# A change to a kernel

A Trainium2 kernel in raw Bass. Each change is traced through the code before it is run; then its result is given, and at the end why.

## The inputs

From the reference program:

~~~python
D_MODEL = 2048
BATCH = 1
SEQ = 256
DEPTH = 2
CHUNK = 64
Q_BLOCK = 128
FOX_HEAD_DIM = 128
FOX_HEADS = D_MODEL // (2 * FOX_HEAD_DIM)
FOX_WIDTH = FOX_HEADS * FOX_HEAD_DIM
CONV_CHANNELS = D_MODEL - FOX_WIDTH
CONV_WIDTH = 31
IN0_WIDTH = 3 * FOX_WIDTH + FOX_HEADS + 2 * CONV_CHANNELS
GDN_HEAD_DIM = 128
GDN_QK_HEADS = D_MODEL // GDN_HEAD_DIM
GDN_V_HEADS = 2 * GDN_QK_HEADS
GDN_QK_WIDTH = GDN_QK_HEADS * GDN_HEAD_DIM
GDN_V_WIDTH = GDN_V_HEADS * GDN_HEAD_DIM
GDN_QKV_WIDTH = 2 * GDN_QK_WIDTH + GDN_V_WIDTH
SHORT_CONV = 4
IN1_WIDTH = GDN_QKV_WIDTH + GDN_V_WIDTH + 2 * GDN_V_HEADS
D_FF = -(-8 * D_MODEL // (3 * 256)) * 256
N_EVEN = (DEPTH + 1) // 2
N_ODD = DEPTH // 2
NORM_EPS = 1e-6
kernel_name = "hybrid_fox_conformer_gdn_trunk"
~~~

The reference program's inputs, by name, type and shape:

~~~text
x: float32 [1, 256, 2048]
norm_mix0: float32 [1, 2048]
w_in0: float32 [1, 2048, 5128]
fgate_bias0: float32 [1, 8]
conv_w0: float32 [1, 31, 1024]
conv_b0: float32 [1, 1024]
conv_ln_g0: float32 [1, 1024]
conv_ln_b0: float32 [1, 1024]
w_out0: float32 [1, 2048, 2048]
norm_mix1: float32 [1, 2048]
w_in1: float32 [1, 2048, 12352]
short_conv1: float32 [1, 4, 8192]
a_log1: float32 [1, 32]
dt_bias1: float32 [1, 32]
o_norm1: float32 [1, 128]
w_out1: float32 [1, 4096, 2048]
norm_ffn: float32 [2, 2048]
w_gate: float32 [2, 2048, 5632]
w_up: float32 [2, 2048, 5632]
w_down: float32 [2, 5632, 2048]
final_norm: float32 [2048]
~~~

## The kernel

This version passes the check below. Parts that the changes do not touch are left out, as marked.

~~~python
import math
from contextlib import ExitStack
import concourse.bass as bass
from concourse import mybir
F32 = mybir.dt.float32
F32R = mybir.dt.float32r
BF16 = mybir.dt.bfloat16
ALU = mybir.AluOpType
ACT = mybir.ActivationFunctionType
AX = mybir.AxisListType
P = 128
T = 256
TT = T // P
D = 2048
KT = D // P
GW = 512
GM = GW // P
NCH = 4
# ... lines 19 to 22 left out
CT = 8
F_COL = 3 * 1024
GLU_COL = F_COL + HEADS0
QK_HEADS = 16
V_HEADS = 32
SETS = 4
SQ = QK_HEADS // SETS
SV = V_HEADS // SETS
# ... lines 31 to 33 left out
CB, LG, LB, ON, NVEC = 80, 88, 96, 104, 105
NORM_COL = (G_MIX0, G_FFN0, G_MIX1, G_FFN1, G_FINAL)
class Group:
    def __init__(self, w, col, rhs, kind, kc=4, row=0, step=0, at=0, norm=None):
        self.w, self.col, self.rhs, self.kind = w, col, rhs, kind
        self.kc, self.row, self.step, self.at, self.norm = kc, row, step, at, norm
class Segment:
# ... lines 41 to 49 stand in the diff
        self.G = s.first + len(s.groups) * i + b
    def count(self, base, which):
        return base + len(which) * self.i + which.index(self.b)
    @property
    def scaled(self):
        return self.count(self.s.scaled, self.s.scaled_of)
    @property
    def conv(self):
        return self.count(self.s.conv, self.s.conv_of)
    @property
    def silu(self):
        return self.count(self.s.silu, self.s.silu_of)
    @property
    def starts(self):
        return isinstance(self.i, int) and self.i == 0 and self.b == 0
def plan():
# ... lines 66 to 84 left out
    segs = [Segment("glu", 2, [Group("in0", GLU_COL, "x", "glu_val", step=GW, norm=0),
                               Group("in0", GLU_COL + 1024, "x", "glu_gate", step=GW)]),
            Segment("qkv", 2, [Group("in0", 1024 * n, "x", f"fox{n}", step=GW) for n in range(3)]),
            Segment("out0", 4, [Group("out0", 0, "h0", "resid", step=GW, norm=1)])]
    segs += ffn(0, 1)
    segs += [Segment("in1_first", 1, qkv(0)),
             Segment("in1", SETS - 1, z(0) + qkv(1), deltanet=True),
             Segment("in1_last", 1, z(SETS - 1) + [Group("out1", GW * n, "x", "resid", at=n) for n in range(4)],
                     deltanet=True),
             Segment("out1b", 4, [Group("out1", 0, "h0", "resid", row=2048, step=GW, norm=3)])]
    segs += ffn(1, 3)
    at = resid = pair = scaled = conv = silu = 0
    for n, s in enumerate(segs):
        s.first, s.scaled, s.conv, s.silu = at, scaled, conv, silu
        at += s.n * len(s.groups)
        scaled += s.n * len(s.scaled_of)
        conv += s.n * len(s.conv_of)
        silu += s.n * len(s.silu_of)
        s.next_kc = segs[n + 1].groups[0].kc if n + 1 < len(segs) else 0
        s.resid, s.pair = resid, pair
        resid += s.n * sum(g.kind == "resid" for g in s.groups)
        if s.groups[0].kind == "gate":
            pair += s.n
    return segs
def trunk(nc, x, norm_mix0, w_in0, fgate_bias0, conv_w0, conv_b0, conv_ln_g0, conv_ln_b0, w_out0,
# ... lines 110 to 117 left out
    seg_of = {}
# ... lines 119 to 122 left out
    with ctx:
# ... lines 124 to 128 left out
        def sb(name, shape, dt=F32, at=None):
            size = 2 if dt == BF16 else 4
            for s in shape[1:]:
                size *= s
            if at is None:
                at = region((size + 31) // 32 * 32)
            return nc.alloc_sbuf_tensor_at(name, shape, dt, offset=base + at)
        base = (nc.sbuf_base + 31) // 32 * 32
        raw = sb("raw", [P, NCH, 4, GW])
        w_hi = sb("w_hi", [P, 2, 4, GW], F32R)
        w_lo = sb("w_lo", [P, 2, 4, GW], F32R)
        x_at = region(KT * 2 * T * 4)
        xs = sb("xs", [P, KT, 2, T], F32R, at=x_at)
        h_at = region(2 * KT * 2 * T * 4)
# ... lines 143 to 147 left out
        ut = sb("ut", [P, GM, T])
        gt = sb("gt", [P, GM, T])
# ... lines 150 to 159 left out
        vec = sb("vec", [P, NVEC])
# ... lines 161 to 167 left out
        rstd_c = sb("rstd_c", [P, TT])
# ... lines 169 to 182 left out
        conv = sb("conv", [P, CT, T], at=xn_at)
# ... lines 184 to 190 left out
        wsm_s = sb("wsm_s", [P, KT, P], F32R, at=h1 + 20480)
        qk_in = sb("qk_in", [P, 2, SQ, T], at=h_at)
        ys = sb("ys", [P, SQ, T], at=h_at + 4096)
        vs = sb("vs", [P, SV, T], at=h_at + 8192)
        vb = sb("vb", [P, SV, TT, P], at=h_at + 8192)
        X = sb("X", [P, SV, TT, P], at=h_at + 16384)
        Lb = sb("Lb", [P, 1056], at=h_at + 16384)
# ... lines 198 to 203 stand in the diff
        L = sb("L", [P, SV, 3, P], at=h_at + 40960)
        os_ = sb("os", [P, SQ, 4, P], at=h_at + 40960)
        og_old = sb("og_old", [P, SV, T], at=h_at + 40960)
        I = sb("I", [P, SV, 3, P], at=h_at + 53248)
        qk_sq = sb("qk_sq", [P, 2, SQ, T], at=xn_at)
# ... lines 209 to 218 left out
        o_rs = sb("o_rs", [P, SQ, 4])
        assert top[0] <= 212800, top[0]
        ctx.enter_context(nc.sbuf_tensor("arena", [P, top[0] // 4], F32))
        acc = ctx.enter_context(nc.psum_tensor("acc", [P, GM, GW], F32))
        aux = [ctx.enter_context(nc.psum_tensor(f"aux{n}", [P, 512], F32)) for n in range(4)]
        def sem(name):
            return ctx.enter_context(nc.semaphore(name))
        raw_in = [sem(f"raw_in{n}") for n in range(NCH)]
        hi_ready, lo_ready, w_used = sem("hi_ready"), sem("lo_ready"), sem("w_used")
        acc_ready, tmp_ready, acc_free = sem("acc_ready"), sem("tmp_ready"), sem("acc_free")
        const_in, x_in, const_step, const_pe, const_cp = (sem(n) for n in
            ("const_in", "x_in", "const_step", "const_pe", "const_cp"))
        x_trans, x_copied = sem("x_trans"), sem("x_copied")
        resid_added, sq_made, sq_added = sem("resid_added"), sem("sq_made"), sem("sq_added")
        ss_ready, rms_ready, rstd_ready = sem("ss_ready"), sem("rms_ready"), sem("rstd_ready")
        xn_ready, xsh_ready, xs_ready = sem("xn_ready"), sem("xsh_ready"), sem("xs_ready")
        gate_silu, h_prod, h_hi, h_ready = sem("gate_silu"), sem("h_prod"), sem("h_hi"), sem("h_ready")
        wsm_in, wsm_hi, wsm_lo, wsm_mm = [sem(f"wsm_in{n}") for n in range(2)], sem("wsm_hi"), sem("wsm_lo"), sem("wsm_mm")
        sp_dve, sp_act = sem("sp_dve"), sem("sp_act")
        fox_pe0, fox_cp = sem("fox_pe0"), sem("fox_cp")
        glu_sig, glu_made, conv_step = sem("glu_sig"), sem("glu_made"), sem("conv_step")
        conv_start, conv_act, conv_pool = sem("conv_start"), sem("conv_act"), sem("conv_pool")
        ln_pe, ln_dve, ln_act = sem("ln_pe"), sem("ln_dve"), sem("ln_act")
        vt_pe, vt_act = sem("vt_pe"), sem("vt_act")
        fx_pe = [sem(f"fx_pe{p}") for p in range(2)]
        fx_dve = [sem(f"fx_dve{p}") for p in range(2)]
        fx_act = [sem(f"fx_act{p}") for p in range(2)]
        fx_pool = [sem(f"fx_pool{p}") for p in range(2)]
        gg_pe, gg_dve, gg_act = sem("gg_pe"), sem("gg_dve"), sem("gg_act")
        sc_step, conv_silu = sem("sc_step"), sem("conv_silu")
        l2_act, l2_pe, l2_dve = sem("l2_act"), sem("l2_pe"), sem("l2_dve")
# ... lines 250 to 255 stand in the diff
        pool_mark, act_mark = sem("pool_mark"), sem("act_mark")
        fg_tmp, fox_lf = sem("fg_tmp"), sem("fox_lf")
        og_saved, og_back, scaled = sem("og_saved"), sem("og_back"), sem("scaled")
        og_hi, og_ready, sq_zeroed = sem("og_hi"), sem("og_ready"), sem("sq_zeroed")
        y_made, y_pe, y_out, out_sent = sem("y_made"), sem("y_pe"), sem("y_out"), sem("out_sent")
        def rhs_of(g):
            return {"x": xs, "h0": hs[0], "h1": hs[1]}[g.rhs]
        def walk(eng, visit, peel_first=True):
            before = None
            for s in segs:
                last = len(s.groups) - 1
                def round_(i, before, end):
                    for b in range(last + 1):
# ... lines 269 to 271 left out
                        before = here
# ... lines 273 to 278 left out
                elif hi > lo:
                    with eng.Fori(lo, hi) as i:
                        round_(i, Place(s, i - 1, last) if peel_first else None, False)
                if hi < s.n and s.n > lo:
                    round_(s.n - 1, Place(s, s.n - 2, last), True)
                before = Place(s, s.n - 1, last)
# ... lines 285 to 290 stand in the diff
            return here.s.resid + (here.g.at if here.s.name == "in1_last" else here.i)
        def og_rows(j):
            return og_save[bass.ds(SV * P * j, SV * P), :].rearrange("(h p) t -> p h t", p=P)
        def upto(clock, n):
            while clock[0] < n:
                clock[0] += 1
                yield
        def all_heads(eng, sems, value):
            for a in range(SQ):
                eng.wait_ge(sems[a], value)
# ... lines 301 to 306 left out
        def tick(steps, n=1):
            for _ in range(n):
                next(steps[0], None)
        def is_first(G):
            return isinstance(G, int) and G == 0
        def sync_program(sp_e):
            sp_e.dma_start(stage[:], x.rearrange("o (t p) d -> p (o t) d", p=P)).then_inc(x_in, 16)
            def load(here, before, kc):
                g, G = here.g, here.G
# ... lines 316 to 329 left out
        def pool_program(pool):
            steps = [0]
# ... lines 332 to 363 left out
            def post(here):
                s, i, g, G = here.s, here.i, here.g, here.G
# ... lines 366 to 400 left out
            steps = [iter(())]
            def visit(here, before, kc):
                s, i, b, g = here.s, here.i, here.b, here.g
                if s.name == "out0" and here.starts:
                    fox_pool(pool)
                    before = None
# ... lines 407 to 426 left out
                if s.deltanet:
                    if b == 0:
                        steps[0] = gdn_pool(pool, set_of(here))
                    if s.name == "in1_last" and b == 2:
                        all_heads(pool, gd_pe, NP * (SETS - 1) + P_KQ)
                        pool.dma_start(qk_in[:].rearrange("p a b t -> p (a b) t"), og_rows(0)).then_inc(og_back, 16)
                    for c in range(NCH):
                        tick(steps, 6)
                        if s.name == "in1_last" and b == 2 and c == 0:
                            pool.wait_ge(og_ready, 2)
                            pool.dma_start(qk_in[:].rearrange("p a b t -> p (a b) t"), og_rows(1)).then_inc(og_back, 16)
# ... lines 438 to 443 left out
        def scalar_program(act):
            def split_hi(G, c, kc, h):
                act.wait_ge(raw_in[c], 16 * G + 16)
                if not (isinstance(G, int) and G == 0 and c < 2):
                    if c == 1:
                        act.wait_ge(acc_ready, 4 * G)
                    else:
                        act.wait_ge(w_used, 3 * G + (c - 1 if c else 0))
                k = slice(0, 2) if h == 0 else slice(2, kc)
                nc.scalar.activation(w_hi[:, c % 2, k], raw[:, c, k], ACT.Copy).then_inc(hi_ready, 1)
            def sums(G, m):
                act.wait_ge(acc_ready, 4 * G + m + 1)
# ... lines 456 to 461 stand in the diff
                    act.wait_ge(scaled, here.scaled + 1)
                    nc.scalar.activation(gt[:], gt[:], ACT.Silu).then_inc(gate_silu, 1)
                if g.kind == "glu_gate":
                    act.wait_ge(scaled, here.scaled + 1)
                    nc.scalar.activation(gt[:], gt[:], ACT.Sigmoid).then_inc(glu_sig, 1)
                if g.kind == "resid" and g.norm in (1, 2, 3):
# ... lines 468 to 470 left out
                    nc.scalar.activation(xs[:, bass.ds(4 * i, 4), 0, :], xn[:, 0], ACT.Copy).then_inc(xsh_ready, 1)
            def og_upper(c0, count, src):
                for c in range(c0, c0 + count):
                    k = 4 * (c % 4)
                    dst = xs if c < 4 else hs[0]
                    a = 4 * (c % 2)
                    nc.scalar.activation(dst[:, k:k + 4, 0, :], src[:, a:a + 4], ACT.Copy).then_inc(og_hi, 1)
# ... lines 478 to 498 left out
            nc.scalar.activation(bias[:], aux[3][:, 0:72], ACT.Copy).then_inc(const_cp, 1)
# ... lines 500 to 505 left out
            for c in range(4):
                act.wait_ge(xn_ready, c + 1)
                nc.scalar.activation(xs[:, 4 * c:4 * c + 4, 0, :], xn[:, c % 2], ACT.Copy).then_inc(xsh_ready, 1)
            split_hi(0, 0, 4, 0)
            split_hi(0, 0, 4, 1)
            steps = [iter(())]
            def visit(here, before, kc):
                s, i, b, g, G = here.s, here.i, here.b, here.g, here.G
                if s.name == "out0" and here.starts:
                    post(before)
                    before = None
                    ln_act_steps(act)
                    fox_act(act)
                if s.deltanet and b == 0:
                    steps[0] = gdn_act(act, set_of(here))
                qk_old = qk_in[:].rearrange("p a b t -> p (a b) t")
                if s.name == "in1_last" and b == 2:
                    act.wait_ge(og_back, 16)
                    act.wait_ge(acc_ready, 4 * G)
# ... lines 525 to 531 stand in the diff
                for c in range(NCH):
                    def split(h):
                        if c < NCH - 1:
                            split_hi(G, c + 1, g.kc, h)
                        elif kc:
                            split_hi(G + 1, 0, kc, h)
                    split(0)
# ... lines 539 to 544 left out
                    if c == 0 and before is not None:
                        post(before)
                    if here.starts and c == 1 and g.norm is not None and g.kind != "resid" and s.name in NORMED:
                        norm_act(act, g.norm)
                    narrow_act(act, here, c)
                    if s.name == "qkv":
                        conv_taps_act(act, 12 * i + 4 * b + c - 1)
# ... lines 552 to 559 stand in the diff
                        pass
            walk(act, visit)
            norm_act(act, 4)
            for k in range(KT // 2):
                act.wait_ge(y_pe, k + 1)
                for t in range(TT):
                    nc.scalar.activation(stage[:, t, k * T:(k + 1) * T], aux[(2 * k + t) % 4][:, 0:T], ACT.Copy)\
                        .then_inc(y_out, 1)
        def in_turn(steps, on, sum_, split):
            for n, m in enumerate((0, None, 1, None, 2, 3)):
                if on and n in (0, 1, 3, 4):
                    tick(steps)
                if m is not None:
                    sum_(m)
                if on and n in (2, 5):
                    tick(steps)
                if on and n == 1:
                    split(1)
        def act_apart(act):
# ... lines 579 to 603 stand in the diff
            nc.scalar.activation(rms_c[:], aux[0][:, T:T + TT], ACT.Sqrt, bias=eps[:, 0:1], scale=1.0 / D)\
                .then_inc(rms_ready, 1)
        def narrow_act(act, here, c):
            n = here.G - here.s.first
# ... lines 608 to 621 left out
        def small_act(act, which, n):
            act.wait_ge(wsm_in[which], 16)
            nc.scalar.activation(wsm_s[:, :, 0:n], wsm[:, :, 0:n], ACT.Copy).then_inc(wsm_hi, 1)
        def softplus_act(act, n):
            act.wait_ge(sp_dve, SPD * n + 3)
            nc.scalar.activation(sp[2][:], sp[1][:], ACT.Exp, scale=-1.0).then_inc(sp_act, 1)
# ... lines 628 to 649 left out
        def fox_act(act):
            for n in range(HEADS0 // 2):
# ... lines 652 to 657 left out
                for p in range(2):
                    act.wait_ge(fx_pe[p], FOX_TR(n))
                    nc.scalar.activation(pT[:, p], aux[2 * p + 1][:, 0:384], ACT.Copy).then_inc(fx_act[p], 1)
# ... lines 661 to 671 left out
        def gates_act2(act):
            act.wait_ge(gg_pe, 1)
            nc.scalar.activation(gate_c[:].rearrange("p t h -> p (t h)"), aux[1][:, 0:64], ACT.Copy).then_inc(gg_act, 1)
            nc.scalar.activation(gate_n[:, 0], aux[1][:, 0:32], ACT.Copy, scale=-1.0)
            nc.scalar.activation(gate_n[:, 2], aux[1][:, 32:64], ACT.Copy, scale=-1.0).then_inc(gg_act, 1)
            act.wait_ge(gg_pe, 2)
            nc.scalar.activation(tot_c[:], aux[3][0:V_HEADS, 2 * P:2 * P + 1], ACT.Copy)
            nc.scalar.activation(row_l[:, 0], aux[3][0:V_HEADS, 0:P], ACT.Copy)
            nc.scalar.activation(row_l[:, 2], aux[3][0:V_HEADS, P:2 * P], ACT.Copy)
            nc.scalar.activation(row_i[:, 0], aux[3][0:V_HEADS, 0:P], ACT.Copy)
            for n in (1, 2):
                last = nc.scalar.activation(row_i[:, n], aux[3][0:V_HEADS, P:2 * P], ACT.Copy)
            last.then_inc(gg_act, 1)
# ... lines 685 to 691 stand in the diff
            for n in range(4):
                q = n < 2
                nc.scalar.activation(qk_sq[:, n // 2, 2 * (n % 2):2 * (n % 2) + 2, :].rearrange("p a t -> p (a t)"),
                                     aux[n][:], ACT.Ln, bias=eps[:, 1:2] if q else eps[:, 0:1],
                                     scale=float(P) if q else 1.0).then_inc(l2_act, 1)
            act.wait_ge(l2_act, 6 * j + 5)
            nc.scalar.activation(qk_sq[:], qk_sq[:], ACT.Exp, scale=-0.5).then_inc(l2_act, 1)
            for h in range(SV):
# ... lines 700 to 705 left out
                if h % 2:
                    last.then_inc(gd_act[h // 2], 1)
            for h in range(SV):
# ... lines 709 to 714 left out
                if h % 2:
                    last.then_inc(gd_act[h // 2], 1)
# ... lines 717 to 727 left out
            for t, tk, need in ((0, 108, P_U0), (1, 116, P_V1)):
                for a in range(SQ):
                    yield from upto(clock, tk + a)
                    act.wait_ge(gd_pe[a], NP * j + need)
                    nc.scalar.activation(vb[:, 2 * a:2 * a + 2, t], aux[a][:, 0:2 * P].rearrange("p (b c) -> p b c", b=2),
                                         ACT.Copy).then_inc(gd_act[a], 1)
            for a in range(SQ):
                yield from upto(clock, 120 + a)
                act.wait_ge(gd_pe[a], NP * j + P_O)
                for q in range(4):
                    last = nc.scalar.activation(os_[:, a, q], aux[a][:, q * P:(q + 1) * P], ACT.Square,
# ... lines 739 to 748 stand in the diff
            act.wait_ge(gd_pe[a], NP * j + P_LT)
            nc.scalar.activation(L[:, 2 * a:2 * a + 2, 1], aux[a][:, 0:2 * P].rearrange("p (b c) -> p b c", b=2),
                                 ACT.Copy).then_inc(gd_act[a], 1)
        def y_copy(act, j, a, need):
            act.wait_ge(gd_pe[a], NP * j + need)
            if isinstance(j, int) and j == SETS - 1:
                act.wait_ge(og_ready, 4)
            nc.scalar.activation(ys[:, a], aux[a][:, 0:T], ACT.Copy).then_inc(gd_act[a], 1)
        def vector_program(dve):
            def split_lo(G, c, kc, h):
                dve.wait_ge(hi_ready, 8 * G + 2 * c + h + 1)
                k = slice(0, 2) if h == 0 else slice(2, kc)
                nc.vector.tensor_tensor(w_lo[:, c % 2, k], raw[:, c, k], w_hi[:, c % 2, k].bitcast(F32),
                                        ALU.subtract).then_inc(lo_ready, 1)
            def sums(here, m, dst):
                dve.wait_ge(tmp_ready, 4 * here.G + m + 1)
                nc.vector.tensor_tensor(dst, acc[:, m, 0:T], tmp[:, m % 2], ALU.add).then_inc(acc_free, 1)
            def fox_tiles(here):
                return (qT, kT, vT)[int(here.g.kind[3])][:, 4 * here.i:4 * here.i + 4]
            def room(here, before):
                s, i, b, kind = here.s, here.i, here.b, here.g.kind
                if kind == "resid":
                    if not (isinstance(here.i, int) and resid_no(here) == 0):
# ... lines 772 to 779 stand in the diff
                elif kind == "up":
                    if not (isinstance(i, int) and i + s.pair == 0):
                        dve.wait_ge(h_ready, s.pair + i)
                    dve.wait_ge(resid_added, 4 * s.resid)
                elif kind == "glu_val" and i:
# ... lines 785 to 792 stand in the diff
                    return fox_tiles(here)
                return gt[:] if kind in ("gate", "glu_gate") else ut[:]
            def gain_split(n, i):
                for k in range(4):
                    kt = 4 * i + k
                    last = nc.vector.tensor_scalar(xn[:, 0, k],
                                                   xT[:, bass.ds(kt, 1), :].rearrange("p a t -> p (a t)"),
                                                   vec[:, bass.ds(NORM_COL[n] + kt, 1)], None, ALU.mult)
                last.then_inc(xn_ready, 1)
                dve.wait_ge(xsh_ready, 4 * n + i + 1)
                nc.vector.tensor_tensor(xs[:, bass.ds(4 * i, 4), 1, :], xn[:, 0],
# ... lines 804 to 809 stand in the diff
                        dve.wait_ge(xs_ready, 4 * g.norm + here.i)
                        gain_split(g.norm, here.i)
                    return
                dve.wait_ge(acc_free, 4 * here.G + 4)
                dst = place(here)
                nc.vector.tensor_tensor(dst, dst, rstd[:].unsqueeze(1).to_broadcast([P, 4, T]), ALU.mult)\
                    .then_inc(scaled, 1)
            def og_lower(c0, count, src):
                for c in range(c0, c0 + count):
                    k, a = 4 * (c % 4), 4 * (c % 2)
                    dst = xs if c < 4 else hs[0]
# ... lines 821 to 823 left out
            def conv_step_of(here, q):
# ... lines 825 to 829 left out
                if s:
                    dve.wait_ge(sc_step, 2 * n0 + q - 1)
                else:
                    dve.wait_ge(scaled, here.scaled + 1)
# ... lines 834 to 857 left out
            steps = [iter(())]
            def visit(here, before, kc):
                s, i, b, g, G = here.s, here.i, here.b, here.g, here.G
                if s.name == "out0" and here.starts:
                    post(before)
                    before = None
# ... lines 864 to 874 left out
                for c in range(NCH):
                    def split(h):
# ... lines 877 to 880 left out
                    on = s.deltanet
# ... lines 882 to 895 left out
                    if c < NCH - 1:
                        for h in range(4):
                            q = 4 * c + h - 2
                            tick(steps, 1 if on else 0)
# ... lines 900 to 908 stand in the diff
            here = walk(dve, visit)
            R, i = resid_no(here), here.i
            dve.wait_ge(sq_added, 16 * 4 + 4 * i)
            for m in range(GM):
                row = xT[:, 4 * i + m]
                dve.wait_ge(acc_free, 4 * here.G + m + 1)
                nc.vector.tensor_tensor(row, row, ut[:, m], ALU.add).then_inc(resid_added, 1)
# ... lines 916 to 930 left out
        def first_lower(dve, c):
            dve.wait_ge(xsh_ready, c + 1)
            nc.vector.tensor_tensor(xs[:, 4 * c:4 * c + 4, 1, :], xn[:, c % 2],
                                    xs[:, 4 * c:4 * c + 4, 0, :].bitcast(F32), ALU.subtract).then_inc(xs_ready, 1)
# ... lines 935 to 964 left out
        def fox_gate_dve(dve):
# ... lines 966 to 969 left out
            steps = [1]
# ... lines 971 to 1002 left out
        def gates_dve1(dve):
# ... lines 1004 to 1010 left out
            steps = [SPD + 1]
# ... lines 1012 to 1049 left out
        def conv_taps_act(act, n):
            if n == 0:
                act.wait_ge(glu_made, 2)
            for k in range(2 * n + 1, min(2 * n + 3, CONV_W)) if n >= 0 else ():
                if k > 2:
                    act.wait_ge(conv_pool, k - 2)
                for m in range(CT - CONV_DVE):
                    ct = CONV_DVE + m
                    last = nc.scalar.activation(prod[:, k % 2, m], u_pad[:, ct, k:k + T], ACT.Copy,
                                                scale=conv_w[:, k, ct:ct + 1])
# ... lines 1060 to 1119 left out
        def gdn_dve(dve, j):
# ... lines 1121 to 1166 left out
            for a in range(SQ):
                yield from upto(clock, 94 + a)
                dve.wait_ge(gd_pe[a], NP * j + P_Z5)
                z = aux[a][:, T:2 * T].rearrange("p (q n) -> p q n", q=4)
                for r in range(2):
                    low, high = slice(64 * r, 64 * r + 32), slice(64 * r + 32, 64 * r + 64)
                    last = nc.vector.tensor_scalar(tiles(XT, a)[low, :, high], z[low, :, 32 * r:32 * r + 32], -1.0, None,
                                                   ALU.mult)
                last.then_inc(gd_dve[a], 1)
                dve.wait_ge(gd_dve[a], ND * j + D_X5T)
                for r in range(2):
                    low, high = slice(64 * r, 64 * r + 32), slice(64 * r + 32, 64 * r + 64)
                    last = nc.vector.transpose(tiles(X, a)[high, :, low], tiles(XT, a)[low, :, high])
                last.then_inc(gd_dve[a], 1)
            for a in range(SQ):
                yield from upto(clock, 104 + a)
                dve.wait_ge(gd_pe[a], NP * j + P_Z6)
                z = aux[a][:, T:2 * T].rearrange("p (q n) -> p q n", q=4)
                nc.vector.tensor_scalar(tiles(XT, a)[0:64, :, 64:P], z[0:64], -1.0, None, ALU.mult).then_inc(gd_dve[a], 1)
            for a in range(SQ):
                yield from upto(clock, 112 + a)
                dve.wait_ge(gd_pe[a], NP * j + P_P)
                v1 = vb[:, 2 * a:2 * a + 2, 1]
# ... lines 1190 to 1206 stand in the diff
            def link(ins):
                done[0] += 1
                ins.then_inc(inv_dve, 1)
# ... lines 1210 to 1230 left out
            def cols(m):
# ... lines 1232 to 1292 left out
            assert done[0] == N_SOLVE, done[0]
        def gdn_pool(pool, j):
            clock = [0]
# ... lines 1296 to 1302 stand in the diff
                pool.dma_start(dst[:].rearrange("p h n c -> p (h n c)"),
                               g_rows[src:src + 1, bass.ds(n * j, n)].to_broadcast([P, n])).then_inc(rows_in, 16)
            pool.memset(XT[:], 0.0).then_inc(gd_pool, 1)
# ... lines 1306 to 1319 left out
            for r in range(4):
                part = slice(32 * r, 32 * r + 32)
                for t in range(TT):
                    dst = l_diag[16 * r:16 * r + 16].rearrange("(h t) (i c) -> i h t c", t=TT, c=32)[:, :, t]
                    pool.dma_start(dst, L[part, :, 2 * t, part]).then_inc(ld_out, 16)
# ... lines 1325 to 1331 left out
            for q, (part, c0, c1) in enumerate(((0, 0, 256), (64, 256, 512), (0, 512, 1024))):
# ... lines 1333 to 1335 left out
            pool.wait_ge(gd_pool, NO * j + NO)
            apart(pool)
            for r in range(4):
# ... lines 1339 to 1346 stand in the diff
        def fox_pool(pool):
            for h in range(HEADS0):
                p, n = h % 2, h // 2
# ... lines 1350 to 1354 left out
        def tensor_program(pe):
# ... lines 1356 to 1379 left out
            def narrow(which, n):
                pe.wait_ge(wsm_lo, which + 1)
                for t in range(TT):
                    o = aux[3][:, 2 * n * t:2 * n * (t + 1)]
                    for k in range(KT):
                        fr = slice(t * P, (t + 1) * P)
                        mm(o, xs[:, k, 0, fr], wsm_s[:, k, 0:2 * n], start=k == 0, stop=k == KT - 1,
                           skip_group_check=True)
# ... lines 1388 to 1393 stand in the diff
            def visit(here, before, kc_):
                s, i, b, g, G = here.s, here.i, here.b, here.g, here.G
                r = rhs_of(g)
# ... lines 1397 to 1410 left out
                for c in range(NCH):
                    pe.wait_ge(hi_ready, 8 * G + 2 * c + 2)
# ... lines 1413 to 1418 left out
                    if s.name.startswith("down"):
                        pe.wait_ge(h_ready, DOWN_NEEDS(s, g))
                    if s.name == "out0" and c == 0:
# ... lines 1422 to 1427 stand in the diff
                        for n, (m, k) in enumerate((m, k) for m in rows for k in range(g.kc)):
                            if c == 0 and not low and k == 0:
                                if is_first(G):
                                    pe.wait_ge(x_copied, KT)
                                else:
                                    pe.wait_ge(acc_free, 4 * G + m - 3)
                            kk = g.kc * c + k
                            end = kk == NCH * g.kc - 1
                            cols = slice(m * P, (m + 1) * P)
                            if low:
                                last = mm(acc[:, m, T:2 * T], w_lo[:, c % 2, k, cols], r[:, kk, 0], start=False,
                                          stop=end, skip_group_check=True)
                                if c == NCH - 1 and k == g.kc - 1:
                                    last.then_inc(acc_ready, 1)
                                elif c < NCH - 1 and (m, k) == (GM - 1, g.kc - 1):
                                    last.then_inc(w_used, 1)
                            else:
                                mm(acc[:, m, :], w_hi[:, c % 2, k, cols], r[:, kk], start=kk == 0, stop=end,
                                   skip_group_check=True)
# ... lines 1447 to 1532 left out
        def gdn_pe(pe, mm, tr, j):
# ... lines 1534 to 1543 left out
            for a in range(SQ):
# ... lines 1545 to 1548 left out
                mm(aux[a][:, P:3 * P], k[:, fr(1)], k, start=True, stop=True).then_inc(gd_pe[a], 1)
# ... lines 1550 to 1554 left out
            for a in range(SQ):
                yield from upto(clock, 30 + 3 * a)
                pe.wait_ge(gd_dve[a], ND * j + D_I)
                for b in range(2):
                    last = tr(aux[a][:, fr(b)], L[:, 2 * a + b, 1], ident[:])
                last.then_inc(gd_pe[a], 1)
# ... lines 1561 to 1567 stand in the diff
                last.then_inc(gd_pe[a], 1)
            for a in range(SQ):
                yield from upto(clock, 88 + a)
                pe.wait_ge(inv_dve, N_INV * j + N_INV)
                pe.wait_ge(gd_dve[a], ND * j + D_VB)
# ... lines 1573 to 1577 left out
                last.then_inc(gd_pe[a], 1)
            for a in range(SQ):
                yield from upto(clock, 92 + a)
                pe.wait_ge(gd_act[a], NA * j + A_Y5)
                left_out(mm, a)
            for a in range(SQ):
                yield from upto(clock, 98 + a)
                pe.wait_ge(gd_dve[a], ND * j + D_X5)
# ... lines 1586 to 1589 left out
                last.then_inc(gd_pe[a], 1)
# ... lines 1591 to 1594 left out
            for a in range(SQ):
                yield from upto(clock, 106 + a)
                pe.wait_ge(gd_dve[a], ND * j + D_X6)
                for b in range(2):
                    last = mm(aux[a][:, fr(b)], XT[:, 2 * a + b, 0], vb[:, 2 * a + b, 0], start=True, stop=True)
                last.then_inc(gd_pe[a], 1)
            for a in range(SQ):
                yield from upto(clock, 110 + a)
                pe.wait_ge(gd_act[a], NA * j + A_V0)
                for b in range(2):
                    last = mm(aux[a][:, fr(2 + b)], L[:, 2 * a + b, 1], vb[:, 2 * a + b, 0], start=True, stop=True)
                last.then_inc(gd_pe[a], 1)
            for a in range(SQ):
                yield from upto(clock, 114 + a)
                pe.wait_ge(gd_dve[a], ND * j + D_R1)
                for b in range(2):
                    last = mm(aux[a][:, fr(b)], XT[:, 2 * a + b, 1], vb[:, 2 * a + b, 1], start=True, stop=True)
                last.then_inc(gd_pe[a], 1)
            for a in range(SQ):
                yield from upto(clock, 118 + a)
                pe.wait_ge(gd_act[a], NA * j + A_V1)
                for b in range(2):
                    h = 2 * a + b
                    mm(aux[a][:, fr(2 * b)], I[:, h, 0], vb[:, h, 0], start=True, stop=True)
                    mm(aux[a][:, fr(2 * b + 1)], I[:, h, 1], vb[:, h, 0], start=True, stop=False)
# ... lines 1620 to 1627 stand in the diff
        def scores(pe, mm, j, a):
            pe.wait_ge(gd_dve[a], ND * j + D_L)
            k, q = qk_in[:, 1, a], qk_in[:, 0, a]
            mm(aux[a][:, 0:2 * P], k[:, 0:P], q, start=True, stop=True)
            mm(aux[a][:, 2 * P:3 * P], k[:, P:2 * P], q[:, P:2 * P], start=True, stop=True).then_inc(gd_pe[a], 1)
        def left_out(mm, a):
# ... lines 1634 to 1638 left out
            last.then_inc(gd_pe[a], 1)
# ... lines 1640 to 1651 left out
            vector_program(eng)
        @block.tensor
        def _(eng):
# ... lines 1655 to 1660 stand in the diff
def FOX_S(n):
    return 3 * n if n else 1
def FOX_TR(n):
# ... lines 1664 to 1669 left out
    return 5 * n + 2
SPD = 12
N_CONST = 11
# ... lines 1673 to 1682 stand in the diff
N_INV = N_SOLVE + 4
N_TICKS = 7 + 1 + 3 + 3 + 1 + 1 + 8 + 1
_INS = ["x", "norm_mix0", "w_in0", "fgate_bias0", "conv_w0", "conv_b0", "conv_ln_g0", "conv_ln_b0", "w_out0",
        "norm_mix1", "w_in1", "short_conv1", "a_log1", "dt_bias1", "o_norm1", "w_out1",
        "norm_ffn", "w_gate", "w_up", "w_down", "final_norm"]
def kernel(**inputs):
# ... lines 1689 to 1700 left out
    l_diag = nc.dram_tensor("l_diag", (64, 1024), _mybir.dt.float32, kind="Internal").ap()
# ... lines 1702 to 1706 left out
~~~

## The check

Each version is built for the chip and then run in the instruction-level simulator with its race detector on. The run must end, and the outputs must be finite and agree with the reference within bounds. A version can fail by a data race, a semaphore race, a deadlock, NaN or inf, wrong values, a read of memory that it has not written, or a refusal by the build. The simulator fills memory that was never written with NaN and refuses most reads of bytes that still belong to an earlier tile.

## Change 1, to the kernel above

~~~diff
--- before.py
+++ after.py
@@ -41,9 +41,9 @@
     def __init__(self, name, n, groups, deltanet=False):
         self.name, self.n, self.groups = name, n, groups
         self.deltanet = deltanet
-        self.scaled_of = [b for b, g in enumerate(groups) if g.kind != "resid"]
+        self.scaled_of = [b for b, g in enumerate(groups) if g.kind != "resid" and g.kind[:5] != "gdn_z"]
         self.conv_of = [b for b, g in enumerate(groups) if g.kind[:5] in ("gdn_q", "gdn_k", "gdn_v")]
-        self.silu_of = [b for b, g in enumerate(groups) if g.kind.startswith("gdn")]
+        self.silu_of = self.conv_of
 class Place:
     def __init__(self, s, i, b):
         self.s, self.i, self.b, self.g = s, i, b, s.groups[b]
@@ -198,6 +198,7 @@
         prod8 = sb("prod8", [P, 2, 512], at=h_at + 20480)
         XT = sb("XT", [P, SV, TT, P], at=h_at + 24576)
         zs = sb("zs", [P, SV, T], at=h_at + 32768)
+        zt = sb("zt", [P, SQ, 4, P], at=h_at + 32768)
         row_l = sb("row_l", [V_HEADS, 3, P], at=h_at + 32768)
         row_i = sb("row_i", [V_HEADS, 3, P], at=h_at + 32768 + 1536)
         tot_c = sb("tot_c", [V_HEADS, 1], at=h_at + 32768 + 3072)
@@ -250,6 +251,7 @@
         gd_pe = [sem(f"gd_pe{a}") for a in range(SQ)]
         gd_dve = [sem(f"gd_dve{a}") for a in range(SQ)]
         gd_act = [sem(f"gd_act{a}") for a in range(SQ)]
+        o_scaled = sem("o_scaled")
         gd_pool, inv_dve, rms_o = sem("gd_pool"), sem("inv_dve"), sem("rms_o")
         rows_out, rows_in = sem("rows_out"), sem("rows_in")
         ld_out, ld_in, xd_out, xd_in = sem("ld_out"), sem("ld_in"), sem("xd_out"), sem("xd_in")
@@ -285,6 +287,8 @@
             return before
         def apart(pool):
             pool.sem_inc(pool_mark, 1)
+        def is_z(g):
+            return g.kind[:5] == "gdn_z"
         def set_of(here):
             return here.i if here.s.name == "in1" else SETS - 1
         def resid_no(here):
@@ -456,6 +460,19 @@
                 if not (is_first(G) and m < 2):
                     act.wait_ge(acc_free, 4 * G + m - 1)
                 nc.scalar.activation(tmp[:, m % 2], acc[:, m, T:2 * T], ACT.Copy).then_inc(tmp_ready, 1)
+            def gates(here, m):
+                if m % 2:
+                    t, z = m // 2, int(here.g.kind[5])
+                    act.wait_ge(acc_ready, 4 * here.G + 2 * t + 2)
+                    if m == 1 and z == 0:
+                        act.wait_ge(rstd_ready, 6)
+                        if here.s.name == "in1" and here.starts:
+                            act.wait_ge(rows_out, 32)
+                        else:
+                            act.wait_ge(og_saved, 16 * set_of(here))
+                    cols = acc[:, 2 * z + t, :].rearrange("p (a b c) -> p a b c", a=2, b=2)
+                    nc.scalar.activation(zt[:, 2 * z:2 * z + 2].rearrange("p a (b t) c -> p a b t c", b=2)[:, :, :, t], cols,
+                                         ACT.Silu, scale=rstd_c[:, t:t + 1]).then_inc(acc_free, 2)
             def post(here):
                 s, i, g, G = here.s, here.i, here.g, here.G
                 if g.kind == "gate":
@@ -525,7 +542,7 @@
                     og_upper(0, 2, qk_old)
                 if s.name == "out1b" and here.starts:
                     all_heads(act, gd_dve, ND * SETS)
-                    all_heads(act, gd_pe, NP * SETS)
+                    all_heads(act, gd_act, NA * SETS)
                     act.wait_ge(og_back, 48)
                     og_upper(4, 2, og_old)
                     og_upper(6, 2, zs)
@@ -552,8 +569,8 @@
                     if c < NCH - 1:
                         tick(steps, 4 if s.deltanet else 0)
                     else:
-                        in_turn(steps, s.deltanet, lambda m: sums(G, m), split)
-                    if c == 2 and before is not None and before.g.kind.startswith("gdn"):
+                        in_turn(steps, s.deltanet, lambda m: gates(here, m) if is_z(g) else sums(G, m), split)
+                    if c == 2 and before is not None and before.b in before.s.silu_of:
                         silu_act(act, before)
                 if s.deltanet and b == len(s.groups) - 1:
                     for _ in steps[0]:
@@ -579,25 +596,15 @@
             act.sem_inc(act_mark, 1)
         def silu_act(act, here):
             kind = here.g.kind
-            if here.b in here.s.conv_of:
-                act.wait_ge(sc_step, 8 * here.conv + 8)
-            else:
-                act.wait_ge(scaled, here.scaled + 1)
+            act.wait_ge(sc_step, 8 * here.conv + 8)
             if here.s.name == "in1" and kind == "gdn_q":
                 all_heads(act, gd_pe, NP * here.i + P_KQ)
             if here.s.name == "in1" and kind == "gdn_k":
                 all_heads(act, gd_pe, NP * here.i + P_Z6)
             if here.s.name == "in1" and kind == "gdn_v0":
                 all_heads(act, gd_pe, NP * here.i + P_O)
-            if kind == "gdn_z0":
-                if isinstance(here.i, int) and here.i == 0 and here.s.name == "in1":
-                    act.wait_ge(rows_out, 32)
-                else:
-                    act.wait_ge(og_saved, 16 * set_of(here))
-            dst = {"gdn_q": qk_in[:, 0], "gdn_k": qk_in[:, 1], "gdn_v0": vs[:, 0:4], "gdn_v1": vs[:, 4:8],
-                   "gdn_z0": zs[:, 0:4], "gdn_z1": zs[:, 4:8]}[kind]
-            src = gt if here.b in here.s.conv_of else ut
-            nc.scalar.activation(dst, src[:], ACT.Silu).then_inc(conv_silu, 1)
+            dst = {"gdn_q": qk_in[:, 0], "gdn_k": qk_in[:, 1], "gdn_v0": vs[:, 0:4], "gdn_v1": vs[:, 4:8]}[kind]
+            nc.scalar.activation(dst, gt[:], ACT.Silu).then_inc(conv_silu, 1)
         def norm_act(act, n):
             act.wait_ge(ss_ready, n + 1)
             nc.scalar.activation(rms[:], aux[0][:, 0:T], ACT.Sqrt, bias=eps[:, 0:1], scale=1.0 / D).then_inc(rms_ready, 1)
@@ -685,7 +692,7 @@
         def gdn_act(act, j):
             clock = [0]
             act.wait_ge(gg_act, 5)
-            act.wait_ge(conv_silu, K_SILU + 6 * j)
+            act.wait_ge(conv_silu, K_SILU + 4 * j)
             nc.scalar.activation(qk_sq[:], qk_in[:], ACT.Square).then_inc(l2_act, 1)
             yield from upto(clock, 5)
             act.wait_ge(l2_pe, j + 1)
@@ -739,10 +746,15 @@
                                                 accum_out=o_ss[:, a, q:q + 1])
                 last.then_inc(gd_act[a], 1)
             yield from upto(clock, 125)
-            all_heads(act, gd_act, NA * (j + 1))
+            all_heads(act, gd_act, NA * j + A_SS)
             nc.scalar.activation(o_rs[:], o_ss[:], ACT.Ln, bias=eps[:, 0:1], scale=1.0 / P).then_inc(rms_o, 1)
             act.wait_ge(rms_o, 2 * j + 1)
             nc.scalar.activation(o_rs[:], o_rs[:], ACT.Exp, scale=-0.5).then_inc(rms_o, 1)
+            for a in range(SQ):
+                yield from upto(clock, 134 + a)
+                act.wait_ge(gd_pe[a], NP * j + P_OT)
+                nc.scalar.activation(zs[:, 2 * a:2 * a + 2, :].rearrange("p b t -> p (b t)"), aux[a][:], ACT.Copy,
+                                     scale=vec[:, ON:ON + 1]).then_inc(gd_act[a], 1)
             yield from upto(clock, 144)
             all_heads(act, gd_dve, ND * (j + 1))
         def lt_copy(act, j, a):
@@ -772,8 +784,6 @@
                         dve.wait_ge(resid_added, 4 * resid_no(here))
                     if s.pair:
                         dve.wait_ge(h_ready, s.pair)
-                    if s.name == "in1_last":
-                        dve.wait_ge(conv_silu, s.silu + 2)
                 elif kind == "gate":
                     if not (isinstance(i, int) and i + s.pair == 0):
                         dve.wait_ge(h_prod, s.pair + i)
@@ -785,8 +795,8 @@
                     dve.wait_ge(glu_made, i)
                 elif kind.startswith("gdn"):
                     dve.wait_ge(resid_added, 4 * s.resid)
-                    if before is not None and before.g.kind.startswith("gdn"):
-                        dve.wait_ge(conv_silu, before.silu + 1)
+                    if not (s.name == "in1_first" and b == 0):
+                        dve.wait_ge(conv_silu, here.silu)
             def place(here):
                 kind = here.g.kind
                 if kind.startswith("fox"):
@@ -804,6 +814,8 @@
                                         xs[:, bass.ds(4 * i, 4), 0, :].bitcast(F32), ALU.subtract).then_inc(xs_ready, 1)
             def post(here):
                 g = here.g
+                if is_z(g):
+                    return
                 if g.kind == "resid":
                     if g.norm in (1, 2, 3):
                         dve.wait_ge(resid_added, 4 * resid_no(here) + 4)
@@ -900,9 +912,12 @@
                             if taps and 0 <= q < 8:
                                 conv_step_of(before, q)
                     else:
-                        room(here, before)
-                        dst = place(here)
-                        in_turn(steps, on, lambda m: sums(here, m, dst[:, m]), split)
+                        if is_z(g):
+                            in_turn(steps, on, lambda m: None, split)
+                        else:
+                            room(here, before)
+                            dst = place(here)
+                            in_turn(steps, on, lambda m: sums(here, m, dst[:, m]), split)
                 if s.deltanet and b == len(s.groups) - 1:
                     for _ in steps[0]:
                         pass
@@ -1190,17 +1205,10 @@
                 nc.vector.tensor_tensor(v1, v1, aux[a][:, T:2 * T].rearrange("p (b c) -> p b c", b=2), ALU.subtract)\
                     .then_inc(gd_dve[a], 1)
             for a in range(SQ):
-                yield from upto(clock, 127 + a)
-                dve.wait_ge(gd_pe[a], NP * j + P_O)
-                dve.wait_ge(rms_o, 2 * j + 2)
-                nc.vector.tensor_tensor(os_[:, a], aux[a][:].rearrange("p (q c) -> p q c", q=4),
-                                        o_rs[:, a].unsqueeze(2).to_broadcast([P, 4, P]), ALU.mult).then_inc(gd_dve[a], 1)
-            for a in range(SQ):
-                yield from upto(clock, 131 + a)
-                dve.wait_ge(gd_pe[a], NP * j + P_OT)
-                dve.wait_ge(conv_silu, 6 * j + 6)
-                z = zs[:, 2 * a:2 * a + 2, :].rearrange("p b t -> p (b t)")
-                nc.vector.scalar_tensor_tensor(z, aux[a][:], vec[:, ON:ON + 1], z, ALU.mult, ALU.mult)\
+                yield from upto(clock, 122 + a)
+                dve.wait_ge(gd_act[a], NA * j + A_SS)
+                dve.wait_ge(acc_free, 4 * (seg_of["in1"][0].first + 6 * j + 1) + 4)
+                nc.vector.tensor_tensor(os_[:, a], aux[a][:].rearrange("p (q c) -> p q c", q=4), zt[:, a], ALU.mult)\
                     .then_inc(gd_dve[a], 1)
         def invert(dve, j):
             done = [0]
@@ -1296,7 +1304,7 @@
             def over_heads(m):
                 return m.unsqueeze(1).to_broadcast([P, SV, P])
             if not (isinstance(j, int) and j == 0):
-                all_heads(pool, gd_dve, ND * j)
+                all_heads(pool, gd_act, NA * j)
                 apart(pool)
             n = SV * 3 * P
             for src, dst in ((0, L), (1, I)):
@@ -1339,8 +1347,14 @@
                 part = slice(32 * r, 32 * r + 32)
                 pool.dma_start(XT[part].rearrange("p h t c -> p (h t) c")[:, :, part],
                                x_diag[16 * r:16 * r + 16].rearrange("q (i c) -> i q c", c=32)).then_inc(xd_in, 16)
+            yield from upto(clock, 127)
+            pool.wait_ge(rms_o, 2 * j + 2)
+            for a in range(SQ):
+                pool.wait_ge(gd_dve[a], ND * j + D_OS)
+                nc.gpsimd.tensor_tensor(os_[:, a], os_[:, a], o_rs[:, a].unsqueeze(2).to_broadcast([P, 4, P]), ALU.mult)\
+                    .then_inc(o_scaled, 1)
             yield from upto(clock, 144)
-            all_heads(pool, gd_dve, ND * (j + 1))
+            all_heads(pool, gd_act, NA * (j + 1))
             apart(pool)
             pool.dma_start(og_rows(j), zs[:]).then_inc(og_saved, 16)
             pool.wait_ge(og_saved, 16 * j + 16)
@@ -1388,6 +1402,25 @@
                         last = mm(o[:, 0:n], xs[:, k, 1, fr], wsm_s[:, k, 0:n], start=False, stop=k == KT - 1,
                                   skip_group_check=True)
                 last.then_inc(wsm_mm, 1)
+            def z_products(here, c):
+                G, z = here.G, int(here.g.kind[5])
+                for low, tokens in Z_QUARTER if c < NCH - 1 else Z_LAST:
+                    if low:
+                        pe.wait_ge(lo_ready, 8 * G + 2 * c + 2)
+                    elif c == 0:
+                        pe.wait_ge(acc_free, 4 * G - (4 if z else 2))
+                    w = w_lo if low else w_hi
+                    for n, (t, k, h) in enumerate((t, k, h) for t in tokens for k in range(4) for h in range(1 if low else 2)):
+                        kk = 4 * c + k
+                        last = mm(acc[:, 2 * z + t, :], xs[:, kk, h, t * P:(t + 1) * P], w[:, c % 2, k, :],
+                                  start=kk == 0 and not low and h == 0, stop=low and kk == KT - 1, skip_group_check=True)
+                        if low and k == 3:
+                            if c == NCH - 1:
+                                last.then_inc(acc_ready, 2)
+                            elif t == TT - 1:
+                                last.then_inc(w_used, 1)
+                        if n % 4 == 3:
+                            tick(steps)
             pe.wait_ge(const_step, N_CONST)
             pe.wait_ge(const_cp, 4)
             steps = [iter(())]
@@ -1422,6 +1455,9 @@
                         pe.wait_ge(ln_dve, 4)
                         for p in range(2):
                             pe.wait_ge(fx_dve[p], 5 * HEADS0 // 2)
+                    if is_z(g):
+                        z_products(here, c)
+                        continue
                     for low, rows in QUARTER if c < NCH - 1 else LAST_QUARTER:
                         if low:
                             pe.wait_ge(lo_ready, 8 * G + 2 * c + 2)
@@ -1561,7 +1597,7 @@
             for a in range(SQ):
                 yield from upto(clock, 44 + a)
                 pe.wait_ge(gd_act[a], NA * j + A_LT)
-                pe.wait_ge(conv_silu, 6 * j + 4)
+                pe.wait_ge(conv_silu, 4 * j + 4)
                 for b in range(2):
                     for t in range(TT):
                         last = tr(aux[a][:, fr(2 * b + t)], vs[:, 2 * a + b, fr(t)], ident[:])
@@ -1620,8 +1656,8 @@
                     last = mm(aux[a][:, fr(2 * b + 1)], I[:, h, 2], vb[:, h, 1], start=False, stop=True)
                 last.then_inc(gd_pe[a], 1)
             for a in range(SQ):
-                yield from upto(clock, 129 + a)
-                pe.wait_ge(gd_dve[a], ND * j + D_OS)
+                yield from upto(clock, 131 + a)
+                pe.wait_ge(o_scaled, SQ * j + a + 1)
                 for q in range(4):
                     last = tr(aux[a][:, fr(q)], os_[:, a, q], ident[:])
                 last.then_inc(gd_pe[a], 1)
@@ -1655,6 +1691,8 @@
             tensor_program(eng)
 QUARTER = ((False, range(GM)), (True, range(GM)))
 LAST_QUARTER = ((False, (0, 1)), (True, (0, 1)), (False, (2, 3)), (True, (2, 3)))
+Z_QUARTER = ((False, range(TT)), (True, range(TT)))
+Z_LAST = ((False, (0,)), (True, (0,)), (False, (1,)), (True, (1,)))
 NORMED = ("glu", "gu0", "in1_first")
 K_SILU = 2
 CONV_DVE = 4
@@ -1673,10 +1711,10 @@
 N_CONST_PE = 3
 P_KK, P_KQ, P_LT, P_VT, P_Y5, P_Z5, P_Y6, P_Z6, P_U0, P_P, P_V1, P_O, P_OT = range(1, 14)
 NP = P_OT
-A_DL, A_DI, A_LT, A_Y5, A_Y6, A_V0, A_V1, A_SS = range(1, 9)
-NA = A_SS
-D_L, D_I, D_VB, D_X5T, D_X5, D_X6, D_R1, D_OS, D_OG = range(1, 10)
-ND = D_OG
+A_DL, A_DI, A_LT, A_Y5, A_Y6, A_V0, A_V1, A_SS, A_OG = range(1, 10)
+NA = A_OG
+D_L, D_I, D_VB, D_X5T, D_X5, D_X6, D_R1, D_OS = range(1, 9)
+ND = D_OS
 O_XT, O_LMASK, O_IMASK, O_XINIT, O_XZERO = 1, 3, 5, 8, 9
 NO = O_XZERO
 N_SOLVE = 14 + 1 + 2 + 2 + 1 + 1 + 8 + 1
~~~

### Trace

1. The hunks in order.
- `Segment`: `scaled_of` drops the z groups; `silu_of` becomes `conv_of`.
- SBUF: `zt` at h_at+32768, over `zs`, `row_l`, `row_i`, `tot_c`. New semaphore `o_scaled`; new helper `is_z`.
- ScalarE: new `gates(here, m)` reads `acc` banks, writes `zt`, increments `acc_free` by 2; og waits change; `in_turn` selects `gates` or `sums`; `silu_act` loses its z branches; `gdn_act` waits 4 per set on `conv_silu` and gains the `zs` copies (`A_OG`).
- VectorE: `room` waits change, `post` returns on z, z groups get `lambda m: None`, the output step becomes one multiply by `zt`.
- GpSimd: waits move to `gd_act`; a multiply of `os_` by `o_rs` increments `o_scaled`.
- TensorE: `z_products` into banks `2 * z + t`; `conv_silu` wait 4j+4; transposes wait on `o_scaled`.
- Constants: `Z_QUARTER`, `Z_LAST`, `A_OG` (NA=9), `D_OG` gone (ND=8).

2. `scaled_of` and `silu_of`. `in1` holds z0, z1, q, k, v0, v1. `scaled` and `silu` now advance 4 per set. After `in1_first` `conv_silu` is 4, and the q group of set 1 waits `conv_silu >= here.silu` = 4. Its fourth increment comes from `silu_act(act, before)` at c == 2 of z0, since `before` is v1 and `before.b in before.s.silu_of`. That is ahead of the q group. The wait is reachable.

3. `zt` bytes. SQ*4*P*4 = 8192 bytes, h_at+32768 to h_at+40960, which ends where `L` and `os_` begin. Does the first z write damage `row_l`/`row_i` before they are stored? `gates` at m == 1, z == 0 waits `rows_out` 32 for the first trip, and `og_saved` 16*set later; the old `silu_act` carried the same guards for the same bytes. The z1 write comes after it on the same engine. Closed.

4. `z_products` shapes. Stationary is `xs[:, kk, h, t*P:(t+1)*P]`, 128 by 128 F32R; moving is `w[:, c % 2, k, :]`, 512 columns; output is one 2 KiB bank. Each bank's first product has kk == 0, high, h == 0, hence start, and low products accumulate. Each bank is its own zero region, so starting bank 1 does not clear bank 0, as the Trainium skill's PSUM page states. In `gates` the source view is [P,2,2,128] and the destination `[:, :, :, t]` gives [P,2,2,128]. Shapes agree; both dtypes are fp32, and ScalarE may read PSUM.

5. Banks between groups. z0 uses banks 0 and 1, and waits `acc_free >= 4G-2`: group G-1's m = 0 and 1 are out. z1 uses banks 2 and 3 and waits 4G-4, which is all four of group G-2. The q group that follows waits 4G+m-3; for m = 0, 4G-3, above the 4G-4 reached when z0 is drained; for m = 2, 4G-1, which only the step to 4G satisfies, when z1 is drained. Safe.

6. Can the two engines that increment `acc_free` be confused? ScalarE's first z0 increment follows `acc_ready >= 4G+2`. That follows `lo_ready` for c = 3 of z0, which VectorE produces after its four `sums` of group G-1. So 4G is reached before ScalarE adds 2. The increments are ordered there.

7. Counters stepped by a normal group, taken one at a time for a z group:
- `acc_ready`: `last.then_inc(acc_ready, 2)` for t = 0 and 1, total 4. Kept.
- `w_used`: one for each of c = 0, 1, 2, at low, k == 3, t == 1. Total 3. Kept.
- `acc_free`: 2 at m = 1, 2 at m = 3. Total 4. Kept.
- `hi_ready`, `lo_ready`: the split calls remain. `in_turn` still calls `split(1)`, and the unprinted VectorE lines are unchanged.
- `tmp_ready`: the printed increment is in ScalarE `sums`: `nc.scalar.activation(tmp[:, m % 2], ...).then_inc(tmp_ready, 1)`. In a z group `sums` is replaced by `gates`, whose only increment is `acc_free`. Nothing is added.

8. Does a consumer still count z groups in `tmp_ready`? VectorE `sums` has `dve.wait_ge(tmp_ready, 4 * here.G + m + 1)`, not in the diff. `here.G` is `s.first + len(s.groups) * i + b`, and `at += s.n * len(s.groups)` still counts z groups. Let F be the `first` of `in1`. After `in1_first`, `tmp_ready` = 4F. z0 is G = F, z1 is G = F+1; both leave it at 4F. q is G = F+2, and VectorE's m = 0 waits for 4F+9.

9. How far can ScalarE raise it? For q, `sums(G, 0)` waits `acc_free >= 4F+7`; z groups brought it to 4F+8, so it runs, giving `tmp_ready` = 4F+1. `sums(G, 1)` waits 4F+8 and runs, giving 4F+2. `sums(G, 2)` waits `acc_free >= 4F+9`, which needs VectorE's first q add. VectorE waits for 4F+9 against 4F+2. Each waits for the other.

10. Could an unprinted line make up the 8? Unprinted lines are unchanged and served a version in which `sums` gave exactly four per group; the switch that skips `sums` is the new `is_z`, and nothing in the diff adds to `tmp_ready`. Later trips would be short by 16, 24 and so on, but they are never reached.

11. Is another fault met before the q group's adds? `gates` reads `rstd_c` after `rstd_ready` 6; the lines that raise it are left out. The reordered output steps (the VectorE multiply at tick 122, GpSimd at 127, ScalarE at 134) check briefly: `os_` is written after `A_SS` and after z1's `acc_free`, GpSimd waits `D_OS` and `rms_o`, the transposes wait `o_scaled` SQ*j+a+1, and the `zs` copies wait `P_OT`, by which time `zt` has been read by all heads at or before that head. Head a = 0 of `zs` covers the bytes of `zt[:, 0]` only. These accesses are guarded, and GpSimd touches no PSUM in them.

12. The finding: z groups stop feeding `tmp_ready`, while VectorE's threshold still counts them. The forecast is a stall on every schedule at the q group of the first `in1` trip, with ScalarE and VectorE waiting on each other. No earlier certain fault was found.

Verdict before the run: it deadlocks (chance of passing: 3 in 100).

### Result

The version deadlocked.

~~~text
DeadlockException: Deadlock detected!
simulate(): machine quiescent with 53 timeline(s) still parked — deadlock:
  core 0 I-10177: parked on SemWait { wait: SyncWait { sync_type: semaphore, id: 108, ant_name: Some("tmp_ready"), wait_mode: sem_ge_imm, wait_value: Some(217), wait_reg: None }, receive_overhead_ns: 7 }
  core 0 I-19215: parked on SemWait { wait: SyncWait { sync_type: semaphore, id: 109, ant_name: Some("acc_free"), wait_mode: sem_ge_imm, wait_value: Some(217), wait_reg: None }, receive_overhead_ns: 29 }
[cut]
~~~

## Trying a fix

Steps 7 to 9 found it. With F = 52, VectorE's `tmp_ready` 217 is 4F+9 and ScalarE's `acc_free` 217 is q's `sums(G, 2)`; the rest of the message is cut. VectorE's threshold must count only groups that run `sums`.

~~~diff
--- before.py
+++ after.py
@@ -45,4 +45,5 @@
         self.conv_of = [b for b, g in enumerate(groups) if g.kind[:5] in ("gdn_q", "gdn_k", "gdn_v")]
         self.silu_of = self.conv_of
+        self.summed_of = [b for b, g in enumerate(groups) if g.kind[:5] != "gdn_z"]
 class Place:
     def __init__(self, s, i, b):
@@ -60,4 +61,7 @@
     def silu(self):
         return self.count(self.s.silu, self.s.silu_of)
+    @property
+    def summed(self):
+        return self.count(self.s.summed, self.s.summed_of)
     @property
     def starts(self):
@@ -94,7 +98,9 @@
              Segment("out1b", 4, [Group("out1", 0, "h0", "resid", row=2048, step=GW, norm=3)])]
     segs += ffn(1, 3)
-    at = resid = pair = scaled = conv = silu = 0
+    at = resid = pair = scaled = conv = silu = summed = 0
     for n, s in enumerate(segs):
         s.first, s.scaled, s.conv, s.silu = at, scaled, conv, silu
+        s.summed = summed
+        summed += s.n * len(s.summed_of)
         at += s.n * len(s.groups)
         scaled += s.n * len(s.scaled_of)
@@ -774,5 +780,5 @@
                                         ALU.subtract).then_inc(lo_ready, 1)
             def sums(here, m, dst):
-                dve.wait_ge(tmp_ready, 4 * here.G + m + 1)
+                dve.wait_ge(tmp_ready, 4 * here.summed + m + 1)
                 nc.vector.tensor_tensor(dst, acc[:, m, 0:T], tmp[:, m % 2], ALU.add).then_inc(acc_free, 1)
             def fox_tiles(here):
~~~

The q group now waits for 4F+1, which ScalarE's `sums(G, 0)` supplies; later trips advance by four groups, as the increments do. `acc_free` and `acc_ready` still step by four in z groups. No instruction or memory is added. The remaining risk is a second fault behind the stall, in `zt`, the new output order or a left-out line that counts old thresholds, since nothing after the first q group has yet run. Chance of passing: 75 in 100.

The patched version passed the check.

The run confirms the recount of `tmp_ready` and shows no second fault behind it, in the simulator; the patched version was not run on a chip. The patch cures the fault, adds no order and gives up nothing. Two readings are too narrow. "ScalarE's `acc_free` 217" may also be TensorE's wait at m = 0 of the k group, 4·55−3. "must count only groups" is one choice: increments in `gates` could also restore the count.

## Why change 1 failed

The rule that decides comes from the code: a threshold computed from a group number is met only if as many increments are made as it counts, here four per group. In the passing kernel ScalarE's `sums` ran in z groups too, four increments each, so `G` served. A chip would hang too, since the Trainium skill's page "Debugging Trainium Hangs" lists unsatisfiable semaphore waits as a cause (not run).

The trace in hindsight. The forecast of the trace was right, and by the real cause; steps 7 to 9 decided it and hold.

Step 10 rested on left-out lines for the absence of another `tmp_ready` increment; the deadlock settles that. Step 11 left open who raises `rstd_ready` to 6, and checked the new output order only briefly. The patched version keeps that wait and that order, so its pass settles both in the simulator. No second fault was named, and none showed.

To carry over. When a change gives some groups a new drain path, list every semaphore that the old path incremented and check that each wait on it counts only increments that are still made. A wait computed from the group number `G` is one such wait; either its count is changed or the new path makes the missing increments.
